# A change to a kernel

A Trainium2 kernel in raw Bass. Each change is traced through the code before it is run; then its result is given, and at the end why.

## The inputs

From the reference program:

~~~python
D_MODEL = 1024
BATCH = 1
SEQ = 512
DEPTH = 1
HEAD_DIM = 64
N_DIFF_HEADS = 4
DIFF_V_DIM = 2 * HEAD_DIM
N_SB_HEADS = 8
DIFF_QK_WIDTH = N_DIFF_HEADS * 2 * HEAD_DIM
DIFF_V_WIDTH = N_DIFF_HEADS * DIFF_V_DIM
SB_WIDTH = N_SB_HEADS * HEAD_DIM
MIX_WIDTH = DIFF_V_WIDTH + SB_WIDTH
QKV_WIDTH = 2 * DIFF_QK_WIDTH + DIFF_V_WIDTH + 3 * SB_WIDTH
QKV_SPLITS = (DIFF_QK_WIDTH, 2 * DIFF_QK_WIDTH, 2 * DIFF_QK_WIDTH + DIFF_V_WIDTH,
              2 * DIFF_QK_WIDTH + DIFF_V_WIDTH + SB_WIDTH,
              2 * DIFF_QK_WIDTH + DIFF_V_WIDTH + 2 * SB_WIDTH)
D_FF = 2816
CONV_WIDTH = 3
N_BUCKETS = 32
MAX_DISTANCE = 128
Q_BLOCK = 128
RMS_EPS = 1e-6
GRID_W = 64
CTX_LEN = 256
N_Q_HEADS = 8
N_KV_HEADS = 2
GROUP = N_Q_HEADS // N_KV_HEADS
WINDOW = 128
BLOCK = 128
ROPE_THETA = 10000.0
N_FOURIER_GROUPS = 4
FOURIER_GROUP_CH = 128
FOURIER_W = N_FOURIER_GROUPS * FOURIER_GROUP_CH
Q_W = N_Q_HEADS * HEAD_DIM
KV_W = N_KV_HEADS * HEAD_DIM
EPS = 1e-6
NEG = -1e30
def setup_inputs(seed=0):
    out = dict(first_inputs(seed))
    for name, value in second_inputs(seed + 1).items():
        if name != "x":
            out[name + "_2"] = value
    return out
def setup_inputs(seed=0):
    import zlib
    import numpy as np
    out = dict(_drawn_inputs(seed))
    spreads = {}
    factors = {'lambda_q1': 3.856,
     'lambda_k1': 2.799,
     'lambda_q2': 23.482,
     'conv_b': 6.78,
     'ctx_2': 3.563,
     'b_mod_2': 6.204,
     'g_pre1_2': 6.377,
     'g_post1_2': 6.934,
     'g_pre2_2': 4.413,
     'g_post2_2': 6.575,
     'sink_2': 8.0,
     'conv_b_2': 42.199}
    for name, (base, spread) in spreads.items():
        noise = np.random.default_rng([zlib.crc32(name.encode()), seed]).standard_normal(out[name].shape)
        drawn = base * np.exp(spread * noise) if base else spread * noise
        out[name] = __import__('jax').numpy.asarray(drawn.astype(out[name].dtype))
    for name, factor in factors.items():
        out[name] = (out[name] * factor).astype(out[name].dtype)
    return out
~~~

## The kernel

This version passes the check below. Parts that the changes do not touch are left out, as marked.

~~~python
import math
import numpy as np
import concourse.bass as bass
from concourse import mybir
T = 512
D = 1024
NF = 22
EPS = 1e-6
LAM_INIT = 0.2
NEG = -1e30
ZCAP = 320.0
SBNEG = -1e5
# ... lines 13 to 44 left out
def build(nc, a, out):
# ... lines 46 to 49 left out
    for name, size in [("H", 32768), ("A", 49152), ("M", 32768), ("X", 16384), ("W", 40960), ("P", 12288),
# ... lines 51 to 54 left out
    def at(name, region, off, shape, dt=f32):
        return nc.alloc_sbuf_tensor_at(name, shape, dt, offset=R[region] + off).ap()
    Hhi = at("Hhi", "H", 0, [128, 8, T], f32r)
    Hlo = at("Hlo", "H", 16384, [128, 8, T], f32r)
    X = at("X", "X", 0, [128, 8, T])
# ... lines 60 to 92 left out
    G_a, G_b, G_c, G_d, G_r, G_s = (at(n, "G", 2048 * i, [128, T])
                                    for i, n in enumerate(("G_a", "G_b", "G_c", "G_d", "G_r", "G_s")))
    G_abcd = (G_a, G_b, G_c, G_d)
    onehot = at("onehot", "M", 0, [33, 640])
    tbl = at("tbl", "M", 2560, [33, 4, 128])
# ... lines 98 to 100 left out
    brow = at("brow", "M", 4608, [128, 4, 640])
    VS = at("VS", "A", 0, [128, 4, T])
    VD = at("VD", "A", 8192, [128, 4, T])
    QK = {f"{n}{j}": at(f"{n}_{j}", "A", 16384 + 4096 * i + 2048 * j, [128, T])
          for i, n in enumerate(("sq", "sk", "dq", "dk")) for j in range(2)}
# ... lines 106 to 112 left out
    mix_at = {4: ("M", 0, 2048), 5: ("M", 4096, 6144), 0: ("M", 8192, 10240), 6: ("M", 12288, 14336),
              1: ("M", 16384, 18432), 2: ("M", 20480, 22528), 7: ("A", 16384, 20480), 3: ("A", 24576, 28672)}
    MIX = {k: (at(f"mix{k}hi", r, hi, [128, T], f32r), at(f"mix{k}lo", r, lo, [128, T], f32r))
           for k, (r, hi, lo) in mix_at.items()}
    Z = [at(f"Z{i}", "M", 24576 + 4096 * i, [128, 2, T]) for i in range(2)]
    L0 = at("L0", "X", 0, [128, 2, 512])
    L1 = at("L1", "X", 4096, [128, 2, 384])
    L2 = at("L2", "X", 7168, [128, 2, 256])
    L3 = [at(f"L3{i}", "X", 9216 + 1024 * i, [128, 2, 128]) for i in range(2)]
    lhi = [at("L0hi", "G", 0, [128, 2, 512], f32r), at("L1hi", "G", 4096, [128, 2, 384], f32r),
           at("L2hi", "G", 7168, [128, 2, 256], f32r),
           [at(f"L3{i}hi", "G", 9216 + 1024 * i, [128, 2, 128], f32r) for i in range(2)]]
    llo = [at("L0lo", "X", 0, [128, 2, 512], f32r), at("L1lo", "X", 4096, [128, 2, 384], f32r),
           at("L2lo", "X", 7168, [128, 2, 256], f32r),
           [at(f"L3{i}lo", "X", 9216 + 1024 * i, [128, 2, 128], f32r) for i in range(2)]]
    trir = at("trir", "G", 11264, [128, 128], f32r)
    onesr = at("onesr", "G", 11776, [128, 128], f32r)
    sbr = at("sbr", "X", 11264, [128, T])
    sbt = at("sbt", "X", 13312, [128, T])
    Y_A = at("Y_A", "A", 0, [128, 8, T])
    Y_M = at("Y_M", "M", 0, [128, 8, T])
    PART_O = at("PART_O", "H", 0, [128, 8, T])
    ACTV = at("ACTV", "A", 0, [128, NF, T])
    C = [at(f"C{i}", "M", 2048 * i, [128, T]) for i in range(4)]
    sacc = at("sacc", "M", 6144, [128, T])
    d_at = [("M", 8192), ("M", 12288), ("H", 0), ("H", 4096)]
    Dhi = [at(f"Dhi{i}", *d_at[i], [128, T], f32r) for i in range(4)]
    Dlo = [at(f"Dlo{i}", d_at[i][0], d_at[i][1] + 2048, [128, T], f32r) for i in range(4)]
# ... lines 141 to 147 stand in the diff
    Q2 = at("Q2", "A", 0, [128, 4, T])
    K2 = at("K2", "A", 8192, [128, T])
    V2 = at("V2", "A", 10240, [128, 4, 128])
    VT = at("VT", "M", 0, [128, T])
    VCt = at("VCt", "M", 2048, [128, 256])
    KC = at("KC", "A", 12288, [128, 256])
    VC = at("VC", "A", 13312, [128, 2, 128])
    Fhi = at("Fhi", "A", 14336, [128, 4, T], f32r)
    Flo = at("Flo", "A", 22528, [128, 4, T], f32r)
    Ft = at("Ft", "A", 14336, [128, 4, T])
    Fs = at("Fs", "A", 22528, [128, 4, T])
    dftlo = [at(f"dftlo{i}", "P", 4096 * i, [128, 1024], f32r) for i in range(2)]
    AThi = at("AThi", "A", 30720, [128, 4, T], f32r)
    ATlo = at("ATlo", "A", 38912, [128, 4, T], f32r)
    ropeC = at("ropeC", "G", 8192, [128, T])
    ropeS = at("ropeS", "G", 10240, [128, T])
    permc = at("permc", "M", 28672, [128, 128])
    bmf = at("bmf", "M", 29184, [128, 2, 128])
    ccs = at("ccs", "M", 31744, [128, 256])
    GT = at("GT", "M", 0, [128, 16, T])
    PB = [[at("PB00", "E", 0, [128, 640]), at("PB01", "E", 2560, [128, 640])],
          [at("PB10", "E", 5120, [128, 640]), at("PB11", "K", kk + 1024, [128, 640])]]
    PT2 = at("PT2", "G", 0, [128, 2, 2, 640])
    ABhi = at("ABhi", "H", 0, [128, 4, 4, 256], f32r)
    ABlo = at("ABlo", "H", 16384, [128, 4, 4, 256], f32r)
    FOhi = at("FOhi", "A", 14336, [128, 4, T], f32r)
    FOlo = at("FOlo", "A", 22528, [128, 4, T], f32r)
    MGhi = at("MGhi", "H", 0, [128, 8, T], f32r)
    MGlo = at("MGlo", "H", 16384, [128, 8, T], f32r)
    mt = [(at("mt0", "G", 3072, [128, T]), at("mt1", "G", 5120, [128, T])),
          (at("mt2", "G", 7168, [128, T]), at("mt3", "G", 9216, [128, T]))]
    PS = nc.alloc_psum_tensor("PS", [128, 8, T], f32).ap()
    class Events(dict):
        def __missing__(self, name):
            self[name] = nc.alloc_semaphore(name)
            return self[name]
    q = Events()
    RS = {n: i + 1 for i, n in enumerate(("x", "p0", "s", "ctx", "p1a", "n0a", "p1b", "n0b", "p2a", "p2b", "n1a", "n1b",
                                          "p3a", "p3b"))}
    STAT = {n: i + 1 for i, n in enumerate(("x", "p0", "s", "p1a", "p1b", "p2a", "p2b", "p3a", "p3b"))}
# ... lines 188 to 194 stand in the diff
        return 8 if h == "b" else 0
    def source(i):
        if i < len(_FIRST):
            return a["w_" + _FIRST[i][:2]][int(_FIRST[i][2])]
        name = [n for n, _ in _STREAM if CH[n] <= i][-1]
        n = i - CH[name]
        if name == "w_p":
            return a["w_pf" if n % 2 else "w_pa"][n // 2]
        if name in ("w_k2", "w_v2"):
            return a["w_kv2"][int(name == "w_v2")]
        if name == "w_q3":
            return a["w_q2"][3]
        return a[name][2 * n if name == "w_dft" else n]
    def parity_apart(x):
        return x.rearrange("p (s m r) -> p s r m", s=2, r=2)
    def parity_first(x):
        return x.rearrange("p (s r m) -> p s r m", s=2, r=2)
    def by_parity(x):
        return x.rearrange("p (m r) -> p r m", r=2)
    def source_o(i):
        half, n = divmod(i - CH["w_oa"], 4)
        w = a["w_o"][2 * n:2 * n + 2].rearrange("o p c -> p o c")
        return w[:, :, 128:512] if half else w[:, :, 512:896], w[:, :, 896:1024] if half else w[:, :, 0:128]
    def load_to(e, state, n):
        while state[0] < min(n, NCHUNK):
            i = state[0]
            if i >= NS:
                e.wait_ge(q["w_done"], i - NS + 1)
            if CH["w_oa"] <= i < CH["w_up"]:
# ... lines 224 to 227 left out
                continue
# ... lines 229 to 266 left out
    def hx(k):
        return Hhi[:, k, :], Hlo[:, k, :]
    def hx_tok(k, tq):
        return Hhi[:, k, 128 * tq:128 * tq + 128], Hlo[:, k, 128 * tq:128 * tq + 128]
# ... lines 271 to 355 left out
    def sync_program(e):
# ... lines 357 to 363 left out
        for i in range(1, 4):
            e.dma_start(X[:, 2 * i:2 * i + 2, :], a["x"][:, 2 * i:2 * i + 2, :]).then_inc(q[f"l_x{i}"], 16)
# ... lines 366 to 389 left out
        e.dma_start(X, a["x"]).then_inc(q["l_xback"], 16)
# ... lines 391 to 405 left out
        e.wait_ge(q["n_lo"], 16)
# ... lines 407 to 417 left out
        for h in "ab":
            for c in range(8):
                e.wait_ge(q["x_new"], XN[3] + nth(h) + c + 1)
                e.dma_start(out[:, c, HALF[h]], X[:, c, HALF[h]]).then_inc(q["l_out"], 16)
        e.wait_ge(q["l_out"], 256)
        e.nop().then_inc(q["end"], 1)
    def tensor_program(e):
# ... lines 425 to 493 left out
        def sb_scores(s):
# ... lines 495 to 498 left out
            for h in range(2):
                p = slice(64 * h, 64 * h + 64)
                last = e.matmul(PS[:, b + h, 0:w], QK[f"sk{j % 2}"][p, 128 * kb:128 * kb + 128],
                                QK[f"sq{j % 2}"][p, 128 * kb:T], start=True, stop=True)
# ... lines 503 to 632 left out
        for o in range(8):
# ... lines 634 to 639 left out
            elif o >= 5:
                e.wait_ge(q["p_y"], o - 4)
            out_half(o, 1, 0, b)
            out_half(o, 1, 1, b)
        def post_stat(count, bank, cols):
            e.wait_ge(q["p_acc"], count)
            e.matmul(PS[:, bank, cols], ones, G_s[:, cols], start=True, stop=True).then_inc(q["stat"], 1)
        e.wait_ge(q["head_v"], 8)
        e.wait_ge(q["mod"], 4)
        post_stat(7, 7, FULL)
        e.wait_ge(q["p_y"], 8)
# ... lines 651 to 665 left out
        def ctx_sum(c):
            e.wait_ge(q["ctx_sq"], c + 1)
            e.matmul(PS[:, 7, 0:256], ones, G_abcd[2 + c % 2][:, 0:256], start=c == 0,
# ... lines 669 to 672 left out
            chunk_product(e, CH["w_up"] + n, hx, n % 6)
            if 12 <= n < 18:
                ctx_sum(n - 12)
            if n == 19:
                ctx_sum(6)
                ctx_sum(7)
        def down(layer, i0, bank_free):
            for f in range(NF - 2):
                e.wait_ge(q["dd_lo"], NF * layer + f + 1)
                e.wait_ge(q["w_lo"], i0 + f + 1)
                for o in (6, 7, 2, 3, 4, 5, 0, 1):
                    if f == 0:
                        e.wait_ge(*bank_free[o])
                    last = products(e, PS[:, o, :], wtile(i0 + f, o), (Dhi[f % 4], Dlo[f % 4]), f == 0, False)
                last.then_inc(q["w_done"], 1)
            post = 2 * layer + 1
            for h in "ab":
                for i, o in enumerate(DN_ORDER):
                    if h == "b":
                        e.wait_ge(q["p_y"], PY[post] + i + 1)
                    for f in (NF - 2, NF - 1):
                        if h == "a" and i == 0:
                            e.wait_ge(q["dd_lo"], NF * layer + f + 1)
                            e.wait_ge(q["w_lo"], i0 + f + 1)
                        last = products(e, PS[:, o, HALF[h]], wtile(i0 + f, o),
                                        (Dhi[f % 4][:, HALF[h]], Dlo[f % 4][:, HALF[h]]), False, f == NF - 1, h == "b")
                        if h == "b" and i == 7:
# ... lines 700 to 707 stand in the diff
                               (q["up_u"], 42), (q["r_ln"], RS["s"]), (q["r_ln"], RS["ctx"])])
        def squares_sum(layer, h, c, sq):
            e.wait_ge(q["sq_a"], 16 * layer + nth(h) + c + 1)
            e.matmul(PS[:, 6, HALF[h]], ones, sq[c][:, HALF[h]], start=c == 0, stop=c == 7).then_inc(q["sq_mm"], 1)
        def group_half_a(layer, cs, sq):
            for k in range(8):
                e.wait_ge(q["n_lo"], 16 * layer + k + 1)
                for j, c in enumerate(cs):
                    if k == 0:
                        e.wait_ge(q["w_lo"], c + 1)
                    products(e, PS[:, j, HALF["a"]], wtile(c, k), (Hhi[:, k, HALF["a"]], Hlo[:, k, HALF["a"]]), k == 0,
# ... lines 719 to 729 stand in the diff
                for j, c in enumerate(cs):
                    products(e, PS[:, j, HALF["b"]], wtile(c, k), (Hhi[:, k, HALF["b"]], Hlo[:, k, HALF["b"]]), k == 0,
                             False)
            for j, c in enumerate(cs):
                for k in range(5, 8):
                    if j == 0:
                        e.wait_ge(q["n_lo"], 16 * layer + 8 + k + 1)
                    last = products(e, PS[:, j, HALF["b"]], wtile(c, k), (Hhi[:, k, HALF["b"]], Hlo[:, k, HALF["b"]]),
                                    False, k == 7)
                last.then_inc(q["w_done"], 1)
# ... lines 740 to 746 stand in the diff
            if c == 2 or c == 4:
                acc_columns(3 + c // 2, 7, 8 * (c // 2 - 1))
        e.wait_ge(q["hc_lo"], 8)
        chunk_product(e, cK, hcx, 4, done=False, width=256).then_inc(q["kvc_mm"], 1)
        cs = [cK, CH["w_q2"], CH["w_q2"] + 1, CH["w_q2"] + 2]
        e.wait_ge(q["r_ln"], RS["n0a"])
        post_stat(PA[1] + 14, 6, HALF["b"])
        group_half_a(0, cs, sq_a)
        chunk_product(e, cV, hcx, 5, done=False, width=256).then_inc(q["kvc_mm"], 1)
        group_half_b(0, cs)
        def rope(i, x):
            e.wait_ge(q["qk2_ev"], i + 1)
            if i:
                e.wait_ge(q["rp"], 3 * (i - 1) + 1)
            else:
                e.wait_ge(q["l_c2"], 48)
                e.wait_ge(q["kvc_ev"], 2)
            e.matmul(PS[:, 5, :], permc, x, start=True, stop=True).then_inc(q["rp_mm"], 1)
        def v_turn():
            e.wait_ge(q["v2_ev"], 1)
            for i in range(4):
                last = e.transpose(PS[:, 4, 128 * i:128 * i + 128], VT[:, 128 * i:128 * i + 128], ident)
            last.then_inc(q["v2_mm"], 1)
            for i in range(2):
                last = e.transpose(PS[:, 0, 128 * i:128 * i + 128], VCt[:, 128 * i:128 * i + 128], ident)
            last.then_inc(q["v2_mm"], 1)
        e.wait_ge(q["kvc_ev"], 1)
# ... lines 774 to 898 left out
            if h == 0:
                last.then_inc(q["p_mm"], 1)
            e.wait_ge(q["fo_lo"], 4)
            last = chunk_product(e, cf, lambda k: (FOhi[:, k, :], FOlo[:, k, :]), b + 1, range(4), done=h == 1,
                                 off=4 * h, nk=4)
            if h == 0:
                last.then_inc(q["p_mm"], 1)
        for o in range(6):
            if o == 0:
                e.wait_ge(q["a_olo"], 8)
            elif o == 1:
                e.wait_ge(q["g_ev"], 16)
            elif o % 2 == 0:
                e.wait_ge(q["mg_ab"], 10 + o)
            e.wait_ge(q["w_lo"], CH["w_out2"] + o + 1)
            for k in range(8):
                if o == 0:
                    e.wait_ge(q["mg_lo"], k + 1)
                last = products(e, PS[:, OUT_BANK[o], :], wtile(CH["w_out2"] + o, k), (MGhi[:, k, :], MGlo[:, k, :]),
                                k == 0, k == 7)
            last.then_inc(q["w_done"], 1)
        e.wait_ge(q["mg_ab"], 16)
        for h in "ab":
            for o in (6, 7):
                if h == "a":
                    e.wait_ge(q["w_lo"], CH["w_out2"] + o + 1)
                else:
                    e.wait_ge(q["p_y"], PY[2] + o + 1)
# ... lines 927 to 936 stand in the diff
                post_stat(PA[2] + 9, 7, HALF["b"])
        e.wait_ge(q["p_y"], PY[3])
        e.wait_ge(q["r_ln"], RS["n1a"])
        group_half_a(1, range(CH["w_up2"], CH["w_up2"] + 4), sq_b)
        group_half_b(1, range(CH["w_up2"], CH["w_up2"] + 4))
        def up2_free(n):
            return (q["up2_act"], n // 2 + 1) if n % 2 else (q["up2_c"], n + 2)
        for n in range(4, 2 * NF):
            if n >= 6:
                e.wait_ge(*up2_free(n - 6))
            if n == 26:
                e.wait_ge(q["r_ln"], RS["n1b"])
                acc_columns(10, 6, 0)
                acc_columns(11, 6, 8)
            chunk_product(e, CH["w_up2"] + n, hx, n % 6)
        down(1, CH["w_down2"], [up2_free(42), up2_free(43), up2_free(38), up2_free(39), up2_free(40), up2_free(41),
                                (q["mod"], 6), (q["r_ln"], RS["p2b"])])
        e.wait_ge(q["r_ln"], RS["p3a"])
        post_stat(PA[3] + 14, 6, HALF["b"])
    def scalar_program(e):
        hs = [0]
        def split_to(n):
            hi_to(e, hs, n)
        def act(o, i, func, sem, **kw):
            return e.activation(o, i, func, **kw).then_inc(q[sem], 1)
        e.dma_start(X[:, 0:2, :], a["x"][:, 0:2, :]).then_inc(q["l_x0"], 16)
        e.wait_ge(q["l_vec"], 16)
        act(csil, vc("c", n=16), ACT.Silu, "setup_act")
        ln_exp(e)
        def scaled_x(c):
            e.wait_ge(q[f"l_x{c // 2}"], 16)
            act(Hhi[:, c, :], X[:, c, :], ACT.Identity, "h_hi", scale=vc("g_pre1", c))
# ... lines 969 to 972 left out
        for c in range(8):
# ... lines 974 to 977 left out
            act(G_abcd[c % 4] if c else G_s, X[:, c, :], ACT.Square, "x_sq")
# ... lines 979 to 986 left out
        def rstd(dst, bank, cols, stat, n, norm):
            e.wait_ge(stat, n)
            act(dst, PS[:, bank, cols], ACT.Ln, "r_ln", bias=epsc, scale=1.0 / D)
# ... lines 990 to 1001 left out
        def sb_logs(s):
# ... lines 1003 to 1010 left out
            act(lb, lb, ACT.Ln, "sb_e", bias=onec)
# ... lines 1012 to 1017 left out
        def d_exps(s):
# ... lines 1019 to 1022 left out
            for m in range(2):
                act(DL[s % 2][:, m, 0:n], DL[s % 2][:, m, 0:n], ACT.Exp, "d_e", bias=dmx[:, s % 4, m:m + 1],
# ... lines 1025 to 1031 left out
        def head_out(head, bank, r, v, done, count):
# ... lines 1033 to 1035 left out
            act(r, PS[:, bank, :], ACT.Square, "head_q")
            act(v, PS[:, bank, :], ACT.Copy, "head_v")
        def head_rstd(head, r, dim):
            n = HN[head]
            e.wait_ge(q["head_st"], n + 1)
            act(r, PS[:, 6, :], ACT.Ln, "head_ln", bias=epsc, scale=1.0 / dim)
# ... lines 1042 to 1049 left out
        def v_out(u):
            n = UNITS[u]
            if n[1] == "v":
# ... lines 1053 to 1057 left out
                act((VS if n[0] == "s" else VD)[:, tq, :], PS[:, UNIT_BANK[u], :], ACT.Identity, "v_ev",
# ... lines 1059 to 1097 left out
        def post_chunk(layer, i, o, bank, cols, acc, sq=None):
            if acc:
                e.wait_ge(q["p_acc"], PA[layer] + acc)
            act((sq or (G_abcd[i % 2] if i else G_s))[:, cols], PS[:, bank, cols], ACT.Square, "p_sq")
            act((Y_M if layer == 2 else Y_A)[:, o, cols], PS[:, bank, cols], ACT.Copy, "p_y")
        def post_rstd(norm, bank, cols):
            rstd(G_r[:, cols], bank, cols, q["stat"], STAT[norm], norm)
        first_heads(7)
        for o in range(8):
            split_to(CH["w_ob"] + o // 2 + AHEAD)
            e.wait_ge(q["p_y"], o + 1)
            if o >= 3:
                e.wait_ge(q["p_acc"], o - 2)
            act(G_abcd[o % 2] if o else G_s, Y_A[:, o, :], ACT.Square, "p_sq")
        post_rstd("p0", 7, FULL)
        def scaled(c):
            e.wait_ge(q["x_new"], c + 1)
            act(Hhi[:, c, :], X[:, c, :], ACT.Identity, "h_hi", scale=vc("g_pre2", c))
            if c >= 3:
                e.wait_ge(q["s_acc"], c - 2)
            act(G_abcd[2 + c % 2] if c else sacc, X[:, c, :], ACT.Square, "s_sq")
# ... lines 1119 to 1133 left out
        def ctx_step(i):
            if i < 8:
# ... lines 1136 to 1139 left out
                act(G_abcd[2 + i % 2][:, 0:256], Xc[:, i, :], ACT.Square, "ctx_sq")
            elif i == 9:
                ln_exp(e)
                rstd(G_r[:, 0:256], 7, HALF["a"], q["ctx_mm"], 8, "ctx")
            elif i >= 10:
                c = i - 10
                v = G_abcd[2 + c % 2][:, 0:256]
                e.wait_ge(q["ctx_v"], c + 1)
                if c == 0:
                    e.wait_ge(q["gains"], 2)
                act(v, v, ACT.Identity, "ctx_n", scale=G1c[:, c:c + 1], bias=MOD[:, c, 1:2])
# ... lines 1151 to 1153 left out
            if n % 2 == 0:
                e.wait_ge(q["up_c"], 2 * n + 2)
                act(C[n % 4], C[n % 4], ACT.Gelu_apprx_tanh, "up_g")
            if 9 <= n < 27:
                ctx_step(n - 9)
        for n in range(2 * NF):
            if n >= 4:
                split_to(CH["w_up"] + n + AHEAD)
            if n in (2 * NF - 5, 2 * NF - 3):
                prep_hi(0, CH["w_down"], (n - 2 * NF + 5) // 2)
            e.wait_ge(q["up_u"], n + 1)
            if n >= 4:
                e.wait_ge(q["up_act"], n // 2 - 1)
            act(C[n % 4], G_abcd[n % 2], ACT.Identity, "up_m", bias=vc("cb", n // 2 + NF * (n % 2)),
                scale=vc("cw", 88 + n // 2 + NF * (n % 2)))
            if n:
                up1_second(n - 1)
        up1_second(2 * NF - 1)
        def down(layer, i0):
            ln_exp(e)
            prep_hi(layer, i0, 2)
            for f in range(NF - 2):
                if f + 3 < NF:
                    prep_hi(layer, i0, f + 3)
                split_to(i0 + f + AHEAD)
            split_to(i0 + NF - 2 + AHEAD)
            post = 2 * layer + 1
            for h in "ab":
# ... lines 1182 to 1187 stand in the diff
                        e.wait_ge(q["dn_o"], 15 * layer + nth(h) + i + 1)
                    if h == "a":
# ... lines 1190 to 1197 stand in the diff
            act(sq[c][:, HALF[h]], X[:, c, HALF[h]], ACT.Square, "sq_a")
        def norm_rstd(layer, h):
            rstd(G_r[:, HALF[h]], 6, HALF[h], q["sq_mm"], 16 * layer + nth(h) + 8, f"n{layer}{h}")
        def normed(layer, h, c, shift):
# ... lines 1202 to 1208 stand in the diff
        norm_rstd(0, "a")
        for c in range(8):
            normed(0, "a", c, MOD[:, c, 0:1])
            if c == 3:
                post_rstd("p1b", 6, HALF["b"])
        split_to(CH["w_q3"])
        for c in range(8):
            squared(0, "b", c, sq_a)
        norm_rstd(0, "b")
        for c in range(8):
            normed(0, "b", c, MOD[:, c, 0:1])
        e.wait_ge(q["kvc_mm"], 1)
        act(KC, PS[:, 4, 0:256], ACT.Copy, "kvc_ev")
        e.wait_ge(q["kvc_mm"], 2)
        act(VCt, PS[:, 5, 0:256], ACT.Copy, "kvc_ev")
        e.wait_ge(q["w_done"], CH["w_k2"] + 1)
        act(K2, PS[:, 0, :], ACT.Copy, "qk2_ev")
        for j in range(3):
            e.wait_ge(q["w_done"], CH["w_q2"] + j + 1)
            act(Q2[:, j, :], PS[:, 1 + j, :], ACT.Copy, "qk2_ev")
        split_to(CH["w_f2"])
        e.wait_ge(q["w_done"], CH["w_q3"])
        act(VT, PS[:, 4, :], ACT.Copy, "v2_ev")
        split_to(CH["w_q3"] + AHEAD)
        e.wait_ge(q["w_done"], CH["w_f2"])
        act(Q2[:, 3, :], PS[:, 6, :], ACT.Copy, "qk2_ev")
        e.wait_ge(q["v2_mm"], 1)
        act(V2, PS[:, 4, :].rearrange("p (a b) -> p a b", a=4), ACT.Copy, "v2_ev")
# ... lines 1237 to 1258 left out
        def a_exps(p):
# ... lines 1260 to 1264 left out
            for h in range(2):
                act(PB[p % 2][h][:, 0:n], flat[h][:, 0:n], ACT.Exp, "a_e", bias=anm[:, p % 2, h:h + 1],
# ... lines 1267 to 1307 left out
            if o % 2 == 0:
                split_to(CH["w_p"] + o + AHEAD)
            for i in (o, 8 + o):
                e.wait_ge(q["g_ev"], i + 1)
                act(GT[:, i, :], GT[:, i, :], ACT.Sigmoid, "sig")
            if o % 2 and o < 7:
                split_to(CH["w_p"] + o + 1 + AHEAD)
            e.wait_ge(q["mg_v"], o + 1)
            if o == 0:
                e.wait_ge(q["w_done"], CH["w_p"])
            act(MGhi[:, o, :], mt[o % 2][0], ACT.Copy, "mg_hi")
        split_to(CH["w_out2"] + AHEAD)
        for o in range(6):
            if o == 0:
                e.wait_ge(q["mg_lo"], 8)
            split_to(CH["w_out2"] + o + AHEAD)
            e.wait_ge(q["w_done"], CH["w_out2"] + o + 1)
            post_chunk(2, o, o, OUT_BANK[o], FULL, o - 2 if o >= 3 else 0)
        ln_exp(e)
        split_to(CH["w_up2"] + 3)
        for o in (6, 7):
            e.wait_ge(q["out2_mm"], o - 5)
            post_chunk(2, o, o, OUT_BANK[o], HALF["a"], o - 2)
        post_rstd("p2a", 7, HALF["a"])
        e.wait_ge(q["w_done"], CH["w_out2"] + 7)
        post_chunk(2, 6, 6, OUT_BANK[6], HALF["b"], 6 - 2)
        squared(1, "a", 0, sq_b)
        squared(1, "a", 1, sq_b)
# ... lines 1336 to 1342 stand in the diff
                split_to(CH["w_up2"] + 4)
        norm_rstd(1, "a")
        for c in range(8):
            normed(1, "a", c, MOD[:, 24 + c, 0:1])
        for c in range(8):
            squared(1, "b", c, sq_b)
        norm_rstd(1, "b")
        for c in range(8):
            normed(1, "b", c, MOD[:, 24 + c, 0:1])
        def up2_second(n):
            if n % 2 == 0:
                e.wait_ge(q["up2_c"], n + 2)
                act(C[n // 2 % 4], C[n // 2 % 4], ACT.Silu, "up2_s")
        split_to(CH["w_up2"] + 4 + AHEAD - 1)
        for n in range(2 * NF):
            f = n // 2
            if n >= 4:
                split_to(CH["w_up2"] + n + AHEAD)
            if n in (2 * NF - 5, 2 * NF - 3):
                prep_hi(1, CH["w_down2"], (n - 2 * NF + 5) // 2)
            if n % 2 == 0:
                e.wait_ge(q["w_done"], CH["w_up2"] + n + 1)
                if f >= 4:
                    e.wait_ge(q["up2_act"], f - 3)
                act(C[f % 4], PS[:, n if n < 6 else n % 6, :], ACT.Identity, "up2_m", bias=vc("db", f),
                    scale=vc("dw", NF + f))
            if n:
                up2_second(n - 1)
        down(1, CH["w_down2"])
        post_rstd("p3b", 6, HALF["b"])
    def vector_program(e):
# ... lines 1374 to 1378 left out
        def ts(o, x, s1, s2, op0, op1, sem):
            return e.tensor_scalar(o, x, s1, s2, op0, op1).then_inc(q[sem], 1)
        def stt(o, x, s1, y, op0, op1, sem):
            return e.scalar_tensor_tensor(o, x, s1, y, op0, op1).then_inc(q[sem], 1)
# ... lines 1383 to 1385 left out
        ts(nsink, vc("sink", n=8), -1.0, 1.0, ALU.mult, ALU.mult, "setup")
        tt(lprod, vc("lam", n=2), vc("lam", 2, n=2), ALU.mult, "setup")
        for c in range(8):
            e.wait_ge(q["h_hi"], c + 1)
            stt(Hlo[:, c, :], X[:, c, :], vc("g_pre1", c), Hhi[:, c, :].bitcast(f32), ALU.mult, ALU.subtract, "h_lo")
# ... lines 1391 to 1394 left out
        ts(gd, vc("subln"), 1.0 - LAM_INIT, 1.0, ALU.mult, ALU.mult, "setup")
        e.wait_ge(q["l_ones"], 16)
        for h in range(4):
            ts(tbl[:, h, :], ones[0:33, :], vec[0:33, COL["table"][0] + h:COL["table"][0] + h + 1], 1.0, ALU.mult,
# ... lines 1399 to 1403 left out
        ts(lamc, lamc, LAM_INIT, 1.0, ALU.add, ALU.mult, "setup")
# ... lines 1405 to 1420 left out
        ts(rtok, PS[:, 7, :].rearrange("p (a b) -> p a b", b=128)[:, :, 0], 1.0, 1.0, ALU.mult, ALU.mult, "setup")
        def sb_logits(s):
# ... lines 1423 to 1429 left out
            stt(Z[s % 2][:, :, 0:w], PS[:, b:b + 2, 0:w], ZCAP, sbmask[:, None, 0:w].to_broadcast([128, 2, w]), ALU.min,
# ... lines 1431 to 1436 left out
        def sb_exponents(s):
# ... lines 1438 to 1440 left out
            stt(z, z, 0.125, PS[:, b:b + 2, 0:sb_geom(s)[2]], ALU.mult, ALU.subtract, "sb_a")
        def d_logits(s):
# ... lines 1443 to 1449 left out
            stt(l[:, :, 0:n], PS[:, b:b + 2, 0:n], 0.125, BW[:, h:h + 1, 512 - n:512].to_broadcast([128, 2, n]),
                ALU.mult, ALU.add, "d_l")
            e.wait_ge(q["d_l"], s + 1)
            e.tensor_reduce(dmx[:, s % 4, :], l[:, :, 0:n], AX.X, ALU.max, negate=True).then_inc(q["d_mx"], 1)
        def d_weights(s):
# ... lines 1455 to 1461 left out
            ts(l[:, 1, 0:n], l[:, 1, 0:n], drl[:, g, 0:1], 1.0, ALU.mult, ALU.mult, "d_ch")
            e.wait_ge(q["d_ch"], 3 * s + 3)
            stt(l[:, 0, 0:n], l[:, 0, 0:n], drs[:, g, 0:1], l[:, 1, 0:n], ALU.mult, ALU.subtract, "d_w")
        def head_norm(head, r, v, gain):
            e.wait_ge(q["head_r"], HN[head] + 1)
            stt(v, v, gain, r, ALU.mult, ALU.mult, "head_n")
# ... lines 1468 to 1472 left out
        def mod_part(count):
            for _ in range(count):
# ... lines 1475 to 1482 left out
                if k:
                    e.wait_ge(q["mod_acc"], MOD_OPS[n] + i - nv + 1)
                    stt(o, x, c, o, ALU.mult, ALU.add, "mod_acc")
                else:
# ... lines 1487 to 1489 left out
                    ts(o, x, c, 1.0, ALU.mult, ALU.mult, "mod_acc")
# ... lines 1491 to 1500 left out
        for t in range(16 + LAG + 5):
# ... lines 1502 to 1511 left out
            if t % 4 == 2 and 6 <= t < 20:
                head_norm(("sb", t // 4 - 1), sbr, sbt, vc("sbn"))
            if t % 4 == 3 and t >= 11:
                head_norm(("d", t // 4 - 2), dnr, dnv, gd)
            for u in ENDS.get((t, 0), []):
                qk_out(u)
            if t == 2 or t == 4:
                mod_add(t // 2 - 1, 5, 0)
            if 0 <= t - 1 < 16:
                sb_exponents(t - 1)
            if t <= len(HALVES):
                split_to((LEFT[t - 1] if t else 4) + NS)
            if t in (18, 20, 22):
                split_to(CH["w_oa"] + (t - 16) // 2 + NS)
            if t in T_COLUMNS:
                mod_add(T_COLUMNS[t], 7, 0)
            if 4 <= t < 14:
                mod_part(1)
            if 0 <= d < 16:
                d_logits(d)
            if t < 16:
                sb_log_lo(t)
            if t % 4 == 2 and 6 <= t < 20:
                head_lo(("sb", t // 4 - 1), sbt)
            if t % 4 == 3 and t >= 11:
                head_lo(("d", t // 4 - 2), dnv)
            if t < 14:
                mod_part(T_MOD[t] if t < 4 else T_MOD[t] - 1)
            if t < len(HALVES):
                split_to(LEFT_0[t] + NS)
        def post_sum(layer, n, m, i, cols, sq=None):
            e.wait_ge(q["p_sq"], PY[layer] + n + 1)
            if m > 1:
                e.wait_ge(q["p_acc"], PA[layer] + m - 1)
            tt(G_s[:, cols], G_s[:, cols], (sq or G_abcd[i % 2])[:, cols], ALU.add, "p_acc")
        def residual(layer, h, c, gains):
            cols, n = HALF[h] if h else FULL, XN[layer] + nth(h) + c
            v = G_abcd[c % 2][:, cols]
            if c == 0:
                e.wait_ge(q["r"], RS[f"p{layer}{h}"])
            if c >= 2:
                e.wait_ge(q["x_new"], n - 1)
            tt(v, (Y_M if layer == 2 else Y_A)[:, c, cols], G_r[:, cols], ALU.mult, "p_v")
            e.wait_ge(q["p_v"], n + 1)
            stt(X[:, c, cols], v, gains[:, c:c + 1], X[:, c, cols], ALU.mult, ALU.add, "x_new")
        for o in range(8):
            split_to(CH["w_ob"] + o // 2 + AHEAD)
            e.wait_ge(*o_done(1, o))
            e.wait_ge(q["po_ev"], o + 1)
            tt(Y_A[:, o, :], PS[:, o % 5, :], PART_O[:, o, :], ALU.add, "p_y")
            if o > 1:
                post_sum(0, o - 1, o - 1, o - 1, FULL)
        post_sum(0, 7, 7, 7, FULL)
        def scaled_lo(c):
            e.wait_ge(q["h_hi"], 8 + c + 1)
            stt(Hlo[:, c, :], X[:, c, :], vc("g_pre2", c), Hhi[:, c, :].bitcast(f32), ALU.mult, ALU.subtract, "h_lo")
        e.wait_ge(q["l_xback"], 16)
        residual(0, "", 0, vc("g_post1", n=8))
        residual(0, "", 1, vc("g_post1", n=8))
        scaled_lo(0)
        for k in range(1, 8):
            if k < 7:
                residual(0, "", k + 1, vc("g_post1", n=8))
            scaled_lo(k)
        e.wait_ge(q["mod"], 4)
        stt(G1, MOD[:, 8:16, 0], 1.0, vc("h_pre1", n=8), ALU.add, ALU.mult, "gains")
        stt(G1c, MOD[:, 8:16, 1], 1.0, vc("h_pre1", n=8), ALU.add, ALU.mult, "gains")
# ... lines 1579 to 1582 left out
        def up1_second(n):
            f, is_val = n // 2, n % 2
            col = f + NF * is_val
            u, dst = G_abcd[n % 2], C[n % 4]
            e.wait_ge(q["up_m"], n + 1)
            stt(dst[:, 2:T], u[:, 0:T - 2], vc("cw", col), dst[:, 2:T], ALU.mult, ALU.add, "up_c")
            e.wait_ge(q["up_c"], 2 * n + 1)
            stt(dst[:, 1:T], u[:, 0:T - 1], vc("cw", 44 + col), dst[:, 1:T], ALU.mult, ALU.add, "up_c")
            if is_val:
                e.wait_ge(q["up_g"], f + 1)
                e.wait_ge(q["up_c"], 2 * n + 2)
                tt(ACTV[:, f, :], C[(n - 1) % 4], C[n % 4], ALU.mult, "up_act")
        e.wait_ge(q["r"], RS["s"])
        for n in range(2 * NF):
            if n >= 4:
                split_to(CH["w_up"] + n + AHEAD)
            if n in (2 * NF - 5, 2 * NF - 3):
                prep_lo(0, (n - 2 * NF + 5) // 2)
            e.wait_ge(q["w_done"], CH["w_up"] + n + 1)
            if n >= 2:
                e.wait_ge(q["up_c"], 2 * n - 2)
            tt(G_abcd[n % 2], PS[:, n % 6, :], G_s, ALU.mult, "up_u")
            if n:
                up1_second(n - 1)
        up1_second(2 * NF - 1)
        def down(layer, i0):
            prep_lo(layer, 2)
            for f in range(NF - 2):
                if f + 3 < NF:
                    prep_lo(layer, f + 3)
                if layer == 0:
                    mod_part(D_MOD[f])
                split_to(i0 + f + AHEAD)
# ... lines 1616 to 1621 stand in the diff
        down(0, CH["w_down"])
# ... lines 1623 to 1639 stand in the diff
            residual(1, "a", c, vc("g_post2", n=8))
        down_sums_b(0, 3, 8)
        split_to(CH["w_v2"])
        normed(0, "a", G1, lambda c: MOD[:, c, 0:1])
        for c in range(8):
            residual(1, "b", c, vc("g_post2", n=8))
        split_to(CH["w_q3"])
        normed(0, "b", G1, lambda c: MOD[:, c, 0:1])
        e.wait_ge(q["l_c2"], 48)
        ts(mlowb, bmf[:, 0, :], 1.0, 1.0, ALU.mult, ALU.mult, "bm_cc")
        ts(mhighb, bmf[:, 1, :], 1.0, 1.0, ALU.mult, ALU.mult, "bm_cc")
        ts(identb, ident, 1.0, 1.0, ALU.mult, ALU.mult, "bm_cc")
        def rope(i, x):
            e.wait_ge(q["rp_mm"], i + 1)
            if i == 0:
                e.wait_ge(q["l_rope"], 32)
            else:
                e.wait_ge(q["rp"], 3 * i)
            tt(G_b, PS[:, 5, :], ropeS, ALU.mult, "rp")
            tt(x, x, ropeC, ALU.mult, "rp")
            e.wait_ge(q["rp"], 3 * i + 2)
            tt(x, x, G_b, ALU.add, "rp")
        split_to(CH["w_f2"])
        rope(0, K2)
        mod_adds(4, 10, 7)
        e.wait_ge(q["mod"], 5)
        tt(P1, MOD[:, 16:24, 0], vc("h_post1", n=8), ALU.mult, "gains")
        stt(G2, MOD[:, 32:40, 0], 1.0, vc("h_pre2", n=8), ALU.add, ALU.mult, "gains")
# ... lines 1668 to 1685 left out
        def a_stats(p):
# ... lines 1687 to 1692 left out
            e.tensor_reduce(amx[:, i, :], flat[:, :, 0:n], AX.X, ALU.max, negate=True).then_inc(q["a_st"], 1)
# ... lines 1694 to 1696 left out
            stt(anm[:, i, :], amx[:, i, :], 0.125, nsk, ALU.mult, ALU.min, "a_st")
            e.wait_ge(q["a_st"], 5 * p + 2)
            tt(ask[:, i, :], anm[:, i, :], sink, ALU.add, "a_st")
        def a_scaled(p):
# ... lines 1701 to 1706 left out
            for h in range(2):
                x = PB[i][h][:, 0:n]
                ts(x, x, arc[:, i, h:h + 1], 1.0, ALU.mult, ALU.mult, "a_n")
        def a_out_lo(v):
            qb, j, k0, nl = a_geom(2 * v)
            cols = slice(128 * qb, 128 * qb + 128)
            e.wait_ge(q["a_ohi"], v + 1)
            tt(ATlo[:, j:j + 2, cols], PS[:, 6, 256:512].rearrange("p (a b) -> p a b", a=2),
               AThi[:, j:j + 2, cols].bitcast(f32), ALU.subtract, "a_olo")
# ... lines 1716 to 1772 left out
        for o in (6, 7):
            post_sum(2, o, o, o, HALF["a"])
        for c in range(8):
            residual(2, "a", c, P1)
            if c == 4:
                for o in (6, 7):
                    post_sum(2, 2 + o, 2 + o, o, HALF["b"])
# ... lines 1780 to 1785 left out
        def up2_second(n):
            f = n // 2
            src, dst = PS[:, n % 6, :], C[f % 4]
            if n % 2 == 0:
                e.wait_ge(q["up2_m"], f + 1)
                stt(dst[:, 1:T], src[:, 0:T - 1], vc("dw", f), dst[:, 1:T], ALU.mult, ALU.add, "up2_c")
                e.wait_ge(q["up2_c"], n + 1)
                stt(dst[:, 0:T - 1], src[:, 1:T], vc("dw", 2 * NF + f), dst[:, 0:T - 1], ALU.mult, ALU.add, "up2_c")
# ... lines 1794 to 1798 left out
        for n in range(2 * NF):
# ... lines 1800 to 1807 left out
            if n == 27:
                mod_adds(10, 12, 6)
                e.wait_ge(q["mod"], 6)
                tt(P2, MOD[:, 40:48, 0], vc("h_post2", n=8), ALU.mult, "gains")
        up2_second(2 * NF - 1)
        down(1, CH["w_down2"])
        e.wait_ge(q["gains"], 5)
# ... lines 1815 to 1821 left out
    def gpsimd_program(e):
        for c in range(1, 8):
# ... lines 1824 to 1826 left out
            e.tensor_tensor(G_s, G_s, G_abcd[c % 4], ALU.add).then_inc(q["x_acc"], 1)
        for c in range(1, 8):
# ... lines 1829 to 1831 left out
            e.tensor_tensor(sacc, sacc, G_abcd[2 + c % 2], ALU.add).then_inc(q["s_acc"], 1)
        for c in range(8):
            v = G_abcd[2 + c % 2][:, 0:256]
# ... lines 1835 to 1838 left out
            e.tensor_tensor(v, Xc[:, c, :], G_r[:, 0:256], ALU.mult).then_inc(q["ctx_v"], 1)
            if c:
                e.wait_ge(q["hc_hi"], c)
                w = G_abcd[2 + (c - 1) % 2][:, 0:256]
# ... lines 1843 to 1845 left out
        e.tensor_tensor(HClo[:, 7, :], G_abcd[3][:, 0:256], HChi[:, 7, :].bitcast(f32),
# ... lines 1847 to 1907 left out
def kernel(**inputs):
# ... lines 1909 to 1912 left out
    def cols(v):
# ... lines 1914 to 1928 left out
    put("g_pre1", cols(x["attn_pre_norm"][0]))
    put("g_post1", cols(x["attn_post_norm"][0]))
    put("g_pre2", cols(x["ffn_pre_norm"][0]))
    put("g_post2", cols(x["ffn_post_norm"][0]))
    put("subln", cols(x["diff_subln"][0]))
# ... lines 1934 to 1937 left out
    put("cw", cols(x["conv_w"][0]))
    put("cb", cols(x["conv_b"][0]))
    put("c", np.stack([cols(x["c_2"][0]), cols(x["c_ctx_2"])], axis=2).reshape(128, 16))
    put("bmod", cols(x["b_mod_2"][0]))
    for n, s in (("h_pre1", "g_pre1_2"), ("h_post1", "g_post1_2"), ("h_pre2", "g_pre2_2"), ("h_post2", "g_post2_2")):
        put(n, cols(x[s][0]))
    put("dw", cols(x["conv_w_2"][0]))
    put("db", cols(x["conv_b_2"][0]))
# ... lines 1946 to 1978 left out
~~~

## The check

Each version is built for the chip and then run in the instruction-level simulator with its race detector on. The run must end, and the outputs must be finite and agree with the reference within bounds. A version can fail by a data race, a semaphore race, a deadlock, NaN or inf, wrong values, a read of memory that it has not written, or a refusal by the build. The simulator fills memory that was never written with NaN and refuses most reads of bytes that still belong to an earlier tile.

## Change 1, to the kernel above

~~~diff
--- before.py
+++ after.py
@@ -141,7 +141,8 @@
     Xc = at("Xc", "M", 8192, [128, 8, 256])
     HChi = at("HChi", "M", 16384, [128, 8, 256], f32r)
     HClo = at("HClo", "M", 24576, [128, 8, 256], f32r)
-    sq_m = [at(f"sq_m{i}", "M", 2048 * i, [128, T]) for i in range(14)]
+    sq_m = [at(f"sq_m{i}", "M", 2048 * i, [128, T]) for i in range(15)]
+    n_v = [[G_a, G_b, sq_m[3]], [G_a, G_b, sq_m[14]]]
     sq_p = [G_s, G_b, G_a, G_c, G_d, sq_m[0], sq_m[1], sq_m[2]]
     sq_a = [G_c, G_d, sq_m[0], sq_m[1], sq_m[4], sq_m[5], sq_m[6], sq_m[7]]
     sq_b = [G_c, G_d, *sq_m[8:14]]
@@ -188,7 +189,7 @@
     HALF = {"a": slice(0, 256), "b": slice(256, 512)}
     FULL = slice(0, T)
     DN_ORDER = (6, 7, 0, 1, 2, 3, 4, 5)
-    PY = {0: 0, 1: 8, 2: 24, 3: 34}
+    PY = {0: 0, 1: 8, 2: 23, 3: 33}
     PA = {0: 0, 1: 7, 2: 21, 3: 30}
     XN = {0: 0, 1: 8, 2: 24, 3: 40}
     def nth(h):
@@ -700,8 +701,8 @@
                             last.then_inc(q["w_done"], 1)
                     if h == "a" or i < 7:
                         last.then_inc(q["dn_o"], 1)
-                    if h == "b" and i == 3:
-                        e.wait_ge(q["p_y"], PY[post] + 9)
+                    if h == "b" and i == 1:
+                        e.wait_ge(q["p_yb"], layer + 1)
                         post_stat(PA[post] + 7, 6, HALF["a"])
         e.wait_ge(q["r_ln"], RS["s"])
         down(0, CH["w_down"], [(q["up_u"], 43), (q["up_u"], 44), (q["up_u"], 39), (q["up_u"], 40), (q["up_u"], 41),
@@ -719,11 +720,15 @@
                              k == 7)
                 if k == 5:
                     e.wait_ge(q["r_ln"], RS[f"p{layer + 1}b"])
-                if k in (5, 6):
+                if layer == 0 and k in (5, 6):
                     squares_sum(layer, "b", 2 * k - 10, sq)
                     squares_sum(layer, "b", 2 * k - 9, sq)
-            for c in range(4, 8):
-                squares_sum(layer, "b", c, sq)
+                if layer == 1 and k == 5:
+                    for c in range(8):
+                        squares_sum(layer, "b", c, sq)
+            if layer == 0:
+                for c in range(4, 8):
+                    squares_sum(layer, "b", c, sq)
         def group_half_b(layer, cs):
             for k in range(5):
                 e.wait_ge(q["n_lo"], 16 * layer + 8 + k + 1)
@@ -740,7 +745,7 @@
         def hcx(k):
             return HChi[:, k, :], HClo[:, k, :]
         cK, cV = CH["w_k2"], CH["w_v2"]
-        e.wait_ge(q["p_y"], PY[1] + 16)
+        e.wait_ge(q["p_y"], PY[1] + 15)
         e.wait_ge(q["r_ln"], RS["p1a"])
         for c in range(8):
             squares_sum(0, "a", c, sq_a)
@@ -927,10 +932,10 @@
                 for k in range(8):
                     last = products(e, PS[:, OUT_BANK[o], HALF[h]], wtile(CH["w_out2"] + o, k),
                                     (MGhi[:, k, HALF[h]], MGlo[:, k, HALF[h]]), k == 0, k == 7)
+                    if h == "b" and o == 6 and k == 3:
+                        e.wait_ge(q["p_y"], PY[2] + 2)
+                        post_stat(PA[2] + 7, 7, HALF["a"])
                 last.then_inc(q["out2_mm" if h == "a" else "w_done"], 1)
-                if h == "b" and o == 6:
-                    e.wait_ge(q["p_y"], PY[2] + 2)
-                    post_stat(PA[2] + 7, 7, HALF["a"])
         for c in range(8):
             squares_sum(1, "a", c, sq_b)
             if c == 4:
@@ -1182,6 +1187,11 @@
                 for i, o in enumerate(DN_ORDER):
                     if h == "a" and i == 0:
                         e.wait_ge(q["dd_lo"], NF * layer + 8)
+                    if h == "b" and i == 0:
+                        e.wait_ge(q["p_yb"], layer + 1)
+                        act(sq_p[0][:, HALF[h]], Y_A[:, o, HALF[h]], ACT.Square, "p_sq")
+                        post_rstd(f"p{post}a", 6, HALF["a"])
+                        continue
                     if h == "b" and i == 7:
                         e.wait_ge(q["w_done"], i0 + NF)
                     else:
@@ -1190,8 +1200,6 @@
                         post_chunk(post, i, o, o, HALF[h], i - 2 if i >= 3 else 0)
                     else:
                         post_chunk(post, i, o, o, HALF[h], 0, sq_p[i])
-                    if h == "b" and i == 3:
-                        post_rstd(f"p{post}a", 6, HALF["a"])
         down(0, CH["w_down"])
         def squared(layer, h, c, sq):
             e.wait_ge(q["x_new"], XN[layer + 1] + nth(h) + c + 1)
@@ -1202,7 +1210,7 @@
             e.wait_ge(q["n_v"], 16 * layer + nth(h) + c + 1)
             if c == 0:
                 e.wait_ge(q["w_done"], CH["w_k2"] if layer == 0 else CH["w_up2"])
-            act(Hhi[:, c, HALF[h]], G_abcd[c % 2][:, HALF[h]], ACT.Identity, "n_hi", bias=shift)
+            act(Hhi[:, c, HALF[h]], n_v[layer][c % 3][:, HALF[h]], ACT.Identity, "n_hi", bias=shift)
         for c in range(8):
             squared(0, "a", c, sq_a)
         split_to(CH["w_v2"])
@@ -1336,7 +1344,7 @@
         e.wait_ge(q["w_done"], CH["w_out2"] + 8)
         post_chunk(2, 7, 7, OUT_BANK[7], HALF["b"], 7 - 2)
         for c in range(2, 8):
-            if c == 7:
+            if c == 6:
                 post_rstd("p2b", 7, HALF["b"])
             squared(1, "a", c, sq_b)
             if c == 4:
@@ -1616,6 +1624,9 @@
             split_to(i0 + NF - 2 + AHEAD)
             for i in range(1, 8):
                 post_sum(2 * layer + 1, i, i, i, HALF["a"])
+            o = DN_ORDER[0]
+            e.wait_ge(q["dn_o"], 15 * layer + 9)
+            ts(Y_A[:, o, HALF["b"]], PS[:, o, HALF["b"]], 1.0, 1.0, ALU.mult, ALU.mult, "p_yb")
         def down_sums_b(layer, i0, i1):
             for i in range(i0, i1):
                 post_sum(2 * layer + 1, 8 + i, 7 + i, i, HALF["b"], sq_p[i])
@@ -1623,17 +1634,17 @@
         def normed(layer, h, gains, shift):
             cols, n = HALF[h], 16 * layer + nth(h)
             e.wait_ge(q["r"], RS[f"n{layer}{h}"])
-            for c in range(9):
+            for c in range(10):
                 if c < 8:
-                    if c >= 2:
-                        e.wait_ge(q["n_lo"], n + c - 1)
+                    if c >= 3:
+                        e.wait_ge(q["n_lo"], n + c - 2)
                     elif c == 0:
                         e.wait_ge(q["x_new"], XN[layer + 1] + nth(h) + 8)
                         e.wait_ge(q["gains"], 2 if layer == 0 else 4)
-                    stt(G_abcd[c % 2][:, cols], X[:, c, cols], gains[:, c:c + 1], G_r[:, cols], ALU.mult, ALU.mult, "n_v")
-                if c:
-                    e.wait_ge(q["n_hi"], n + c)
-                    stt(Hlo[:, c - 1, cols], G_abcd[(c - 1) % 2][:, cols], shift(c - 1), Hhi[:, c - 1, cols].bitcast(f32),
+                    stt(n_v[layer][c % 3][:, cols], X[:, c, cols], gains[:, c:c + 1], G_r[:, cols], ALU.mult, ALU.mult, "n_v")
+                if c > 1:
+                    e.wait_ge(q["n_hi"], n + c - 1)
+                    stt(Hlo[:, c - 2, cols], n_v[layer][(c - 2) % 3][:, cols], shift(c - 2), Hhi[:, c - 2, cols].bitcast(f32),
                         ALU.add, ALU.subtract, "n_lo")
         down_sums_b(0, 1, 3)
         for c in range(8):
~~~

### Trace

1. Hunks in order.
- Buffers: `sq_m` grows to 15 (`sq_m[14]` at M 28672..30720). `n_v` lists G_a, G_b and a third buffer: `sq_m[3]` (M 6144..8192) for layer 0, `sq_m[14]` for layer 1.
- `PY` for posts 2 and 3 goes from 24, 34 to 23, 33. `PA` and `XN` stay.
- Tensor `down`: the half-a `post_stat` moves from i == 3 to i == 1 and waits for `p_yb`.
- `group_half_a`: layer 1's half-b square sums all move to k == 5.
- Tensor: `p_y` wait PY[1]+16 becomes +15. In the out2 loop, `post_stat(PA[2] + 7, 7, a)` moves inside product o = 6, half b, after k = 3.
- Scalar `down`: for b, i = 0, a Square reads Y_A instead of PSUM, with no `p_y`; `post_rstd` moves there. `normed` reads `n_v[layer][c % 3]`. `p2b` moves to c == 6.
- Vector `down`: a `ts` copies bank 6 half b to Y_A and increments `p_yb`. `normed` rotates three buffers with lag 2.

2. Does the three-buffer rotation hold? At c = 0, 1, 2 the vector writes buffers 0, 1, 2, and trip 2 then waits `n_hi` n+1 and emits lo 0. Trip 3 rewrites G_a after `n_lo` n+1, which is the vector's read of buffer 0 and follows scalar's read through `n_hi`. Trip 7 rewrites G_b (last used by c = 4) after `n_lo` n+5, which is lo 4. Trip 9 waits `n_hi` n+8 and emits lo 7. Scalar's `n_v` count n+c+1 and its index c % 3 match. The rotation closes.

3. Are the third buffers free? M 6144 was `sacc` and `C[3]`; both uses end before layer 0's down products complete. `sq_p` takes sq_m 0..2 and `sq_a` takes 0, 1, 4..7, so neither meets index 3. M 28672 overlaps permc, bmf and GT[:, 14, :]. Tensor's `mg_ab` 16 wait, after which the last out2 products run, puts GT's use earlier. `sq_b` ends at sq_m[13]. Each n_v buffer is written by the `stt` before `n_v` lets scalar read it. Whether an omitted DMA lands there is not shown.

4. The new `ts`: one fp32 PSUM input, immediates, an SBUF output, all legal on VectorE. It waits `dn_o` 15*layer+9. Tensor increments eight times in half a and once for b, i = 0, so 9 means bank 6 half b is complete. Tensor then works on bank 7. Its later `post_stat` into bank 6 waits for `p_yb` layer+1, so `ts` has left the bank; no collision. Y_A[:, 6] aliases ACTV[:, 6], but the `dn_o` value follows all D products, hence the hi and lo preparation. Scalar waits for `p_yb` before reading Y_A.

5. Can the moved statistic hang? Tensor at b, i = 1 needs `p_acc` PA+7, which takes the half-a sums 1..7. These need only half-a squares, all emitted by scalar before b, i = 0. The vector finishes those sums and then the `ts`. Scalar then takes `r_ln` for the half-a statistic, whose `post_stat` depends on nothing later in scalar. Its next item waits for `dn_o` 15*layer+10, emitted by tensor before that `post_stat`. No cycle appears.

6. Counts of `p_y`. Post 0 gives 8. Post 1 gives 8 in half a and 7 in half b, since the new branch ends in `continue` with no `p_y`: total 23. Post 2 gives 6 full, 2 half a, 2 half b: total 33. `PY` of 23 and 33 fits `p_y`, and PY[1]+15 = 23 fits too. Tensor's `PY[2] + o + 1` and `PY[3]` are therefore right.

7. Who else uses `PY`? `post_sum` has `e.wait_ge(q["p_sq"], PY[layer] + n + 1)`, and this line is not in the diff. Does `p_sq` also lose one? The new branch still runs `act(sq_p[0][:, HALF[h]], Y_A[:, o, HALF[h]], ACT.Square, "p_sq")`. So post 1 still makes 16 increments, and `p_sq` stands at 8 + 16 = 24 when post 2 begins, one above PY[2] = 23.

8. Follow it by hand. In post 2, chunk o = 6 half a is `post_sum(2, 6, 6, 6, HALF["a"])`. It waits `p_sq` 23+6+1 = 30. Six full squares, o = 0..5, already bring `p_sq` to 30; the square for o = 6 makes 31. The other wait is `p_acc` PA[2]+5 = 26, which is the vector's own earlier sum. The tt then reads `G_abcd[0]` = G_a half a, while scalar's `post_chunk(2, 6, 6, ..., HALF["a"])` writes G_a half a. Scalar's own wait there is `p_acc` PA[2]+4 = 25, which does not hold it after this read. Nothing orders the pair.

9. Could another wait before that sum close it? The printed vector code shows only `for o in (6, 7): post_sum(...)`, with each sum starting immediately. For o = 7 the wait is 31, met by o = 6's square, while G_b is written by the o = 7 square at 32. The same gap recurs at half b: `post_sum(2, 2 + o, ...)` with o = 6 waits for 32, the half-a square of o = 7, not the half-b square at 33. The full-width sums stand in left-out lines and are not needed for the finding.

10. Post 3: `p_sq` begins at 34 and PY[3] = 33, so each sum of down layer 1 also waits one square short. For i = 1 it waits for 35, met by i = 0's square, while i = 1's is 36. Post 1 is unaffected, because PY[1] = 8 is still the base of both counters: `down_sums_b` at i = 1 waits 8+9+1 = 18, the second half-b square.

11. Remaining moves. In `group_half_a(1)`, squares at k == 5 wait on `sq_a`; scalar reaches them after `normed(1, "a")`, which needs no tensor result of that group, so there is no cycle. `p2b` at c == 6 needs a statistic that tensor issues around squares_sum c == 4, after squares scalar has emitted. The out2 `post_stat` in the middle of product o = 6 writes bank 7 with `start=True`, which by the Trainium skill's PSUM page clears bits for the whole bank in the quadrants it writes. It is harmless unless OUT_BANK[6] is 7. OUT_BANK is left out; the `PY[2] + 2` wait suggests bank 7 belongs to an earlier chunk.

12. Weighing. Rotation, `p_yb`, the `dn_o` counts and the moved statistics close. `PY` serves two semaphores, and only `p_y` lost an increment. From post 2 on, VectorE may read a square that ScalarE is still writing, with no ordering on any schedule. The race detector should report this before values are compared. Wrong values would be the lesser face of the same fault.

Verdict before the run: it fails with a data race (chance of passing: 3 in 100).

### Result

The version read memory that it had not written, or went out of bounds.

~~~text
RuntimeError: Attempt to read data for sbuf tensor G_b_83 (id: 40) accessed memory that's potentially conflicting with
  - PT2_209 (line 56, 
~~~

## Trying a fix

Steps 7 to 9 found it: `post_sum` counts `p_sq` from `PY[2]` = 23, one short, so VectorE reads `G_b` before its square overwrites `PT2`. The cut message names that stale read. Give `p_sq` its own bases, 24 and 34; step 10's post 3 needs them too.

~~~diff
--- before.py
+++ after.py
@@ -191,4 +191,5 @@
     DN_ORDER = (6, 7, 0, 1, 2, 3, 4, 5)
     PY = {0: 0, 1: 8, 2: 23, 3: 33}
+    PSQ = {0: 0, 1: 8, 2: 24, 3: 34}
     PA = {0: 0, 1: 7, 2: 21, 3: 30}
     XN = {0: 0, 1: 8, 2: 24, 3: 40}
@@ -1549,5 +1550,5 @@
                 split_to(LEFT_0[t] + NS)
         def post_sum(layer, n, m, i, cols, sq=None):
-            e.wait_ge(q["p_sq"], PY[layer] + n + 1)
+            e.wait_ge(q["p_sq"], PSQ[layer] + n + 1)
             if m > 1:
                 e.wait_ge(q["p_acc"], PA[layer] + m - 1)
~~~

Each sum again waits for its own square: 8, 16 and 10 squares precede posts 1, 2 and 3 as 8, 24 and 34, while `p_y` keeps 23 and 33. No square is awaited that ScalarE has yet to reach behind the sum, so no cycle arises. What remains is a second fault hidden behind the first, in `sq_m[14]` or `OUT_BANK`, or a left-out use of `PY` for `p_sq`; each looks unlikely. Chance of passing: 88 in 100.

The patched version passed the check.

The patched version passed, so the short `p_sq` waits explain the refusal; it was not run on a chip. The patch cures the fault: each sum waits for its own square again, with no more order than before the change, and every move of the change stays. The run does not test the post 3 base alone. That the refused read was a full-width sum of post 2 rests on a left-out call. The printed lines show no other place to mend.

## Why change 1 failed

In this code a wait for base + n + 1 meets its own increment only if the base is at least the number of increments made on that semaphore before the post; a lower base lets the wait pass early, which is a fault where nothing else orders the pair. Before the change one `PY` could serve both counters, because `post_chunk` raises `p_sq` and `p_y` once each. The new branch in `down` parts them. A chip could be harmed as well (not run): VectorE could add leftover bytes to the sum of squares, because engines synchronise only through semaphores and no printed wait orders this pair.

The trace in hindsight. Steps 7 to 10 reached the cause with correct counts. The symptom was missed in step 9, "The full-width sums stand in left-out lines and are not needed for the finding". Their calls are left out, but `post_sum` is printed, and so is `post_chunk` with `G_abcd[i % 2] if i else G_s`. At i = 1 a wait of 25 is met by chunk 0's square alone. The declarations of `PT2` at G 0 and `mt0` at G 3072 show whose bytes `G_b` then holds. That read comes before the o = 6 pair of step 8; by then chunks 1, 3 and 5 have rewritten `G_b`.

Step 4 is too wide where it says that the `dn_o` value "follows all D products": at 15*layer+9 the half-b products of the other seven banks are still to come. Its conclusion stands, because the last D tiles were already prepared for the half-a products.

Step 12 expected the race detector to report first, but the run stopped at the refused read. The square at fault had likely not started, because ScalarE first waits for `w_done` of chunk 1.

The second place that step 10 names, post 3 with base 33 against 34, is the same fault; the patched version cures it through `PSQ[3]` = 34.

To carry over. When a change alters the number of increments of one semaphore and edits a base table to match, recount every other semaphore that is waited on through that table. Then follow the first short wait to the first use of a buffer that aliases older data, since that may be a stale read before any race is reported.
